# A change to a kernel

A Trainium2 kernel in Tile. Each change is traced through the code before it is run; then its result is given, and at the end why.

## The inputs

From the reference program:

~~~python
D_MODEL = 1024
BATCH = 1
SEQ = 1024
DEPTH = 1
DEC_BATCH = 8
DEC_SEQ = 1
PAST_LEN = 8192
PAGE_SIZE = 128
BRANCH_W = D_MODEL // 2
N_BRANCH = 3
CONV_W = 3
CONV_GROUPS = 8
CHUNK = 128
SGU_HEADS = 8
SGU_HEAD_DIM = BRANCH_W // SGU_HEADS
POOL_WINDOWS = (2, 4, 8, 16)
POOL_GROUPS = len(POOL_WINDOWS)
POOL_GROUP_DIM = BRANCH_W // POOL_GROUPS
POOL_BUF = max(POOL_WINDOWS) - 1
EPS = 1e-6
IN_SIZES = (BRANCH_W, BRANCH_W, BRANCH_W, BRANCH_W,
            BRANCH_W, BRANCH_W, BRANCH_W,
            BRANCH_W, BRANCH_W,
            D_MODEL, D_MODEL, D_MODEL)
IN_COLS = sum(IN_SIZES)
IN_SPLITS = [int(s) for s in np.cumsum(IN_SIZES)[:-1]]
kernel_name = 'hybrid_conv_sgu_pool_decoder_step'
_first_inputs = setup_inputs
_narrow_inputs = setup_inputs
~~~

The reference program's inputs, by name, type and shape:

~~~text
x_prompt: float32 [1, 1024, 1024]
x_sample: float32 [8, 1, 1024]
c_prompt: float32 [1, 1024]
c_sample: float32 [8, 1024]
state_conv: float32 [1, 8, 2, 512]
state_pool: float32 [1, 8, 15, 512]
w_ada: float32 [1, 1024, 3072]
b_ada: float32 [1, 3072]
norm_g: float32 [1, 1024]
w_in: float32 [1, 1024, 7680]
conv_w: float32 [1, 3, 512]
conv_b: float32 [1, 512]
lnv_g: float32 [1, 512]
lnv_b: float32 [1, 512]
sgu_w: float32 [1, 8, 128, 128]
sgu_b: float32 [1, 8, 128]
pool_w: float32 [1, 4, 128, 128]
pool_b: float32 [1, 512]
pool_scale: float32 [1, 512]
w_branch: float32 [1, 3, 512, 1024]
w_out: float32 [1, 1024, 1024]
final_g: float32 [1024]
~~~

## The kernel

This version passes the check below. Parts that the changes do not touch are left out, as marked.

~~~python
from contextlib import ExitStack
import numpy as np
import concourse.bass as bass
import concourse.tile as tile
from concourse import mybir
from concourse._compat import with_exitstack
from concourse.masks import make_identity
F32 = mybir.dt.float32
F32R = mybir.dt.float32r
AF = mybir.ActivationFunctionType
ALU = mybir.AluOpType
AX = mybir.AxisListType
P = 128
D = 1024
W = 512
SEQ = 1024
NS = 8
T = SEQ + NS
CN = 344
NC = T // CN
KD = D // P
KW = W // P
NH = 8
EPS = 1e-6
SLOT = 1040
NSLOT = 47
NG1 = 6
EARLY = 2
HP, HS = SEQ // 2, NS // 2
H = HP + HS
HC = H // 2
GC = ((0, 416, 4), (416, 356, 4), (772, 252, 2), (SEQ, NS, 1))
QC = ((0, 416, 4, None), (416, 360, 4, 96), (776, 256, 2, 252))
OC = ((128, 388, 4), (644, 388, 4), (0, 256, 2))
OE = 128
WIN = (2, 4, 8, 16)
def f32(ap):
    return ap.bitcast(F32)
@with_exitstack
def hybrid_step_kernel(ctx: ExitStack, tc: tile.TileContext, ins, outs):
    nc = tc.nc
    ctx.enter_context(tc.manual_schedule())
    cp = ctx.enter_context(tc.tile_pool(name="const", bufs=1))
    sp = ctx.enter_context(tc.tile_pool(name="slots", bufs=NSLOT))
    sm = ctx.enter_context(tc.tile_pool(name="small", bufs=2))
    pp = ctx.enter_context(tc.tile_pool(name="psum", bufs=8, space=bass.MemoryType.PSUM))
    dp = ctx.enter_context(tc.tile_pool(name="spill", bufs=1, space=bass.MemoryType.DRAM))
    def S(name, cols=SLOT, dt=F32, rows=P):
        return sp.tile([rows, cols], dt, tag="T", name=name)
    def S3(name, a, b, dt=F32):
        return sp.tile([P, a, b], dt, tag="T", name=name)
    def DR(name):
        return dp.tile([P, T], F32, tag=name, name=name)
    def halves(ap):
        return ap.rearrange("p (h t) -> p h t", h=2)
    def samples(ap):
        return halves(ap)[:, :, HP:H]
    def by_half(ap):
        return ap.rearrange("p (h t) -> p h t", h=2)
    def PS(name):
        return pp.tile([P, 512], F32, tag="ps", name=name)
    V, A_, G_, PE, Q = nc.vector, nc.scalar, nc.gpsimd, nc.tensor, nc.sync
    def split(src, hi, lo):
        A_.activation(hi, src, AF.Copy)
        V.tensor_tensor(lo, src, f32(hi), ALU.subtract)
    def newton(r, v, q):
        V.tensor_tensor(q, r, r, ALU.mult)
        V.scalar_tensor_tensor(q, q, -0.5, v, ALU.mult, ALU.mult)
        V.scalar_tensor_tensor(r, q, 1.5, r, ALU.add, ALU.mult)
    def chunk(c):
        return slice(c * CN, (c + 1) * CN)
    pk = cp.tile([P, 8 * 9 + 24 + 16], F32, name="pk")
# ... lines 73 to 77 left out
    ones = cp.tile([P, P], F32, name="ones")
    V.memset(ones, 1.0)
    eps = cp.tile([P, 1], F32, name="eps")
    G_.memset(eps, EPS)
    ident = cp.tile([P, P], F32, name="ident")
    make_identity(nc, ident)
    sel = cp.tile([P, NS], F32, name="sel")
    V.tensor_reduce(sel, ident.rearrange("p (g j) -> p j g", g=4)[:, 0:NS, :], axis=AX.X, op=ALU.add)
    invc = cp.tile([P, 16], F32, name="invc")
    for t in range(16):
        G_.memset(invc[:, t : t + 1], 1.0 / (t + 1))
    sc = cp.tile([P, KD, 32], F32, name="sc")
    V.memset(sc, 0.0)
    warm = cp.tile([P, 1], F32, name="warm")
# ... lines 92 to 94 left out
    b1 = cp.tile([P, KD], F32, name="b1")
    V.tensor_scalar_add(b1, b_ada[:, 8:16], 1.0)
    Ac = cp.tile([P, KD, 9], F32, name="Ac")
    Sc = cp.tile([P, KD, 9], F32, name="Sc")
    gt = cp.tile([P, KD, 9], F32, name="gt")
    hs = cp.tile([P, KD, 32], F32, name="hs")
# ... lines 101 to 104 left out
    xsm = cp.tile([P, KD, NS], F32, name="xsm")
# ... lines 106 to 121 left out
    def load_ada(k):
        t = [S3(f"ada{k}_{h}", 4, 256) for h in range(2)]
        for h in range(2):
            Q.dma_start(t[h], ins["ada"][k, :, 4 * h : 4 * h + 4, :])
        return t
    def load_w1(k):
        t = S(f"w1r{k}", NG1 * P)
        Q.dma_start(t, ins["w1"][k])
        return t
# ... lines 131 to 145 left out
    def add_square(c, k, xk, acc):
        n = QC[c][1]
        if k == 0:
            acc[c] = S(f"sqa{c}", n)
        sq = sm.tile([P, 512], F32, tag="sq", name=f"sq{c}_{k}")[:, :n] if k else acc[c]
        if c == 1:
            A_.activation(sq, xk[k], AF.Square)
        else:
            G_.tensor_tensor(sq, xk[k], xk[k], ALU.mult)
        if k:
            G_.tensor_tensor(acc[c], acc[c], sq, ALU.add)
    def row_sums(ps, sq, n, nb, start, stop):
        bs = n // nb
        for b in range(nb):
            PE.matmul(ps[:bs, b : b + 1], lhsT=sq[:, b * bs : (b + 1) * bs], rhs=ones[:, 0:1], start=start and b == 0,
                      stop=stop, skip_group_check=True)
    def rsqrt_mean(name, ps, n, nb):
        bs = n // nb
        v, r, q = (sm.tile([P, 4], F32, tag=f"rm{i}", name=f"rm{i}{name}")[:bs, :nb] for i in range(3))
        V.tensor_scalar(v, ps[:bs, :nb], 1.0 / D, EPS, ALU.mult, ALU.add)
        A_.activation(r, ps[:bs, :nb], AF.Sqrt, scale=1.0 / D, bias=eps[:bs])
        V.reciprocal(r, r)
        newton(r, v, q)
        dg = S(f"dg{name}", n)
        V.tensor_tensor(dg[:bs].rearrange("p (b t) -> p b t", b=nb),
                        ident[:bs, :bs].rearrange("p (o t) -> p o t", o=1).to_broadcast([bs, nb, bs]),
                        r.rearrange("p (b o) -> p b o", o=1).to_broadcast([bs, nb, bs]), ALU.mult)
        return dg
    def spread(name, dg, n, nb):
        bs = n // nb
        ps = PS(f"sp{name}")
        PE.matmul(ps[:, :n], lhsT=ones[:bs, :], rhs=dg[:bs, :n], start=True, stop=True)
        return ps[:, :n]
    def rstd(c, src):
        n, nb = QC[c][1:3]
        if c:
            ps = PS(f"ss{c}")
            row_sums(ps, src, n, nb, True, True)
            src = ps
        return rsqrt_mean(f"x{c}", src, n, nb)
    def rstd_all(c, dg):
        n, nb = QC[c][1:3]
        ps = spread(f"x{c}", dg, n, nb)
        r = S(f"rB{c}", n)
        A_.activation(r, ps, AF.Copy)
        return r
    def h_norm(c, k):
        m = QC[c][1]
        th = S(f"th{c}_{k}", 2 * m)
        V.tensor_tensor(th[:, :m], xs[c][k], rs_[c], ALU.mult)
        return th
    def h_mod(c, k, th):
        c0, m, _, at_ = QC[c]
        t, h = th[:, :m], th[:, m:]
        if c == 0:
            V.tensor_scalar(h, t, Ac[:, k, 0:1], Sc[:, k, 0:1], ALU.mult, ALU.add)
        else:
            for a, b in ((0, at_), (at_ + HS, m)):
                if a < b:
# ... lines 205 to 211 left out
    def h_lo(c, k, th):
        c0, m = QC[c][:2]
        V.tensor_tensor(hlo[k][:, c0 : c0 + m], th[:, m:], f32(hhi[k][:, c0 : c0 + m]), ALU.subtract)
    def build_h(c, ks):
        th = {}
        n = len(ks)
        for i in range(n + 2):
            if i < n:
                th[i] = h_norm(c, ks[i])
            if 0 <= i - 1 < n:
                h_mod(c, ks[i - 1], th[i - 1])
            if i - 2 >= 0:
                h_lo(c, ks[i - 2], th[i - 2])
    def ada_mm(k, t):
        ps = PS(f"pada{k}")
        for r in range(2):
            for g in range(4):
                kk = 4 * r + g
                PE.matmul(ps[32 * g : 32 * g + 32, :256], lhsT=sc[:, kk, :], rhs=t[r][:, g, :],
                          start=r == 0, stop=r == 1)
        sb = sm.tile([P, 256], F32, tag="adap", name=f"adap{k}")
        A_.activation(sb, ps[:, :256], AF.Copy)
        return sb, ps[:, 256:512]
    def ada_tr(k, sb, ps):
        for h in range(2):
            PE.transpose(ps[:, h * P : (h + 1) * P], sb[:, h * P : (h + 1) * P], ident)
        s = sm.tile([P, 2, 9], F32, tag="adas", name=f"adas{k}")
        V.tensor_reduce(s, ps.rearrange("p (h g j) -> p h j g", h=2, g=4)[:, :, 0:9, :],
                        axis=AX.X, op=ALU.add)
        V.tensor_scalar(Sc[:, k, :], s[:, 0, :], b_ada[:, k : k + 1], None, ALU.add)
        V.tensor_scalar(Ac[:, k, :], s[:, 1, :], b1[:, k : k + 1], norm_g[:, k : k + 1], ALU.add, ALU.mult)
    w1hi, w1lo = [], []
    def split_w1_hi(k):
        w1hi.append(S(f"w1h{k}", NG1 * P, F32R))
        A_.activation(w1hi[k], w1r[k], AF.Copy)
    def split_w1_lo(k):
        w1lo.append(S(f"w1l{k}", NG1 * P, F32R))
        V.tensor_tensor(w1lo[k], w1r.pop(k), f32(w1hi[k]), ALU.subtract)
    def warm_up(n):
        ps = PS("warm") if n else None
        for i in range(n):
            PE.matmul(ps[:, :P], lhsT=ones, rhs=ones, start=True, stop=True)
    warm_up(13)
    x0 = load_x(0)
    Q.dma_start(xsm, ins["xT3"])
    ada = {0: load_ada(0)}
    w1r = {0: load_w1(0)}
# ... lines 259 to 261 left out
    dg0 = rstd(0, ss0)
    sb = {0: ada_mm(0, ada.pop(0))}
    split_w1_hi(0)
    rs_[0] = rstd_all(0, dg0)
    ada_tr(0, *sb[0])
    build_h(0, [0])
    split_w1_lo(0)
    sb[1] = ada_mm(1, ada.pop(1))
    warm_up(5)
    acc1 = [PS(f"g1_{m}") for m in range(NG1)]
    acc_q = {}
    todo = {}
    def at(k, m, f):
        todo.setdefault((k, m), []).append(f)
    slots = [(k, m) for k in range(2, KD) for m in (0, 2, 4)]
    for i in range(KD):
        at(*slots[i + 1], lambda i=i: add_square(1, i, xs[1], acc_q))
        at(5, 3, lambda i=i: add_square(2, i, xs[2], acc_q))
# ... lines 280 to 283 left out
    def mm3(o, k, f, cols, start, stop):
        PE.matmul(o, lhsT=w1hi[k][:, f], rhs=hhi[k][:, cols], start=start, stop=False)
        PE.matmul(o, lhsT=w1hi[k][:, f], rhs=hlo[k][:, cols], start=False, stop=False)
        PE.matmul(o, lhsT=w1lo[k][:, f], rhs=hhi[k][:, cols], start=False, stop=stop)
    for k in range(KD):
        if k + 2 < KD:
# ... lines 290 to 295 left out
        for m in range(NG1):
            f = slice(m * P, (m + 1) * P)
            if m == 0 and k + 1 < KD:
                split_w1_hi(k + 1)
                split_w1_lo(k + 1)
            if m == (k == 0) and k + 1 < KD:
                ada_tr(k + 1, *sb.pop(k + 1))
                build_h(0, [k + 1])
            if m == NG1 // 2:
                if k + 2 < KD:
                    sb[k + 2] = ada_mm(k + 2, ada.pop(k + 2))
            for f_ in todo.get((k, m), ()):
                f_()
            mm3(acc1[m][:, : QC[0][1]], k, f, slice(0, QC[0][1]), k == 0, k == KD - 1)
    jobs = []
    behind = []
    class Job:
        def __init__(self, dma=None, split=None, mm=None, post=None, dur=0.0, ahead=(34.0, 23.0)):
            self.dma, self.split, self.mm, self.post = dma, split, mm, post
            self.dur, self.ahead = dur, ahead
            jobs.append(self)
    def later(cost, f):
        behind.append((cost, f))
    def do_behind(us=None):
        while behind and (us is None or us > 0):
            cost, f = behind.pop(0)
            f()
            if us is not None:
                us -= cost
    def wjob(name, src, parts, kk, rhs, post, share=None, idx=0, ahead=(34.0, 23.0)):
        st = share if share is not None else {}
        def dma():
            if "raw" in st:
                return
            st["raw"] = S(f"{name}r", parts * kk * P)
            Q.dma_start(st["raw"], src)
        def spl():
            if "hi" in st:
                return
            st["hi"] = S(f"{name}h", parts * kk * P, F32R)
            st["lo"] = S(f"{name}l", parts * kk * P, F32R)
            split(st["raw"], st["hi"], st["lo"])
        def mm():
            rhi, rlo = rhs()
            ps = [PS(f"{name}{idx}p{c}") for c in range(NC)]
            for k in range(kk):
                f = slice((idx * kk + k) * P, (idx * kk + k + 1) * P)
                for c in range(NC):
                    PE.matmul(ps[c][:, :CN], lhsT=st["hi"][:, f], rhs=rhi[k][:, chunk(c)], start=k == 0, stop=False)
                for c in range(NC):
                    PE.matmul(ps[c][:, :CN], lhsT=st["hi"][:, f], rhs=rlo[k][:, chunk(c)], start=False, stop=False)
                for c in range(NC):
                    PE.matmul(ps[c][:, :CN], lhsT=st["lo"][:, f], rhs=rhi[k][:, chunk(c)], start=False,
                              stop=k == kk - 1)
            st["ps", idx] = [p[:, :CN] for p in ps]
        Job(dma, spl, mm, lambda: post(st["ps", idx]), dur=kk * NC * 3 * 0.157, ahead=ahead)
    h_ops = lambda: (hhi, hlo)
    n_w = [0]
    def win_job(name, post):
        wjob(name, ins["win"][n_w[0]], 1, KD, h_ops, post)
        n_w[0] += 1
    def evac(dst, ps, func):
        for c in range(NC):
            A_.activation(dst[:, chunk(c)], ps[c], func)
    y_d = {(br, j): DR(f"yd{br}_{j}") for br in range(3) for j in range(KW)}
    sig_d = {(br, m): DR(f"sd{br}_{m}") for br in range(3) for m in range(KD)}
    def finish_y(y, br, j):
        Q.dma_start(y_d[br, j], y)
    tt = {}
    def t_sums(k):
        a, b = S(f"ha{k}", T), S(f"hb{k}", T)
        G_.tensor_tensor(a, f32(hhi[k]), f32(hlo[k]), ALU.add)
        G_.tensor_tensor(b, f32(hhi[k + 4]), f32(hlo[k + 4]), ALU.add)
        if k % 2 == 0:
            tt["f", k // 2] = S3(f"t1f{k}", 2, H)
        t1 = tt["f", k // 2][:, k % 2, :]
        V.tensor_tensor(t1, a[:, H:], a[:, :H], ALU.subtract)
        t3 = b[:, H:]
        V.tensor_tensor(t3, b[:, H:], a[:, H:], ALU.subtract)
        t2 = a[:, :H]
        V.tensor_tensor(t2, t3, a[:, :H], ALU.add)
        t4 = b[:, :H]
        V.tensor_tensor(t4, b[:, :H], t2, ALU.subtract)
        return t3, t2, t4
    def t_split(n, k, t):
        o = tt[n, k] = S3(f"t{n}_{k}", 2, H, F32R)
        split(t, o[:, 0, :], o[:, 1, :])
    def t_jobs(k):
        st = {}
        later(3.0, lambda: st.update(t=t_sums(k)))
        for i, n in enumerate((3, 2, 4)):
            later(0.7, lambda i=i, n=n: t_split(n, k, st["t"][i]))
    def t1_split():
        for k in range(KW):
            split(tt["f", k // 2][:, k % 2, :], hhi[k][:, H:], hlo[k][:, H:])
        del tt["f", 0], tt["f", 1]
    def b_block(n, k, cols):
        if n in ("B11", "T1"):
            c = slice(cols.start + H * (n == "T1"), cols.stop + H * (n == "T1"))
            return hhi[k][:, c], hlo[k][:, c]
        if n in ("B21", "B22"):
            c = slice(cols.start + H * (n == "B22"), cols.stop + H * (n == "B22"))
            return hhi[k + KW][:, c], hlo[k + KW][:, c]
        return tt[n, k][:, 0, cols], tt[n, k][:, 1, cols]
    def pair_jobs(name, n1, n2, post, o1=None, after=None):
        st = {}
        cs = [slice(i * HC, (i + 1) * HC) for i in range(2)]
        def dma():
            for x, n in (("a", n1), ("b", n2)):
                st[x] = S(f"{name}{x}", KD * P)
                Q.dma_start(st[x], ins["win"][n])
        def spl(i, src):
            def f():
                a, b = st["a"], st["b"]
                if i == 1:
                    s = st["s"] = S3(f"{name}s", 2, W)
                    V.tensor_tensor(s[:, 0, :], b[:, :W], b[:, W:], ALU.add)
                    V.tensor_tensor(s[:, 1, :], s[:, 0, :], a[:, :W], ALU.subtract)
                if i == 4:
                    V.tensor_tensor(b[:, :W], a[:, :W], b[:, :W], ALU.subtract)
                if i == 5:
                    V.tensor_tensor(a[:, W:], a[:, W:], st["s"][:, 1, :], ALU.subtract)
                w = st["w", i] = S3(f"{name}w{i}", 2, W, F32R)
                split(src(), w[:, 0, :], w[:, 1, :])
            return f
        def mm(i, bank, blk, start, stop):
            def f():
                w = st["w", i]
                for s in range(2):
                    if start:
                        st[bank, s] = PS(f"{name}{bank}{s}")
                    o = st[bank, s][:, :HC]
                    for k in range(KW):
                        bh, bl = b_block(blk, k, cs[s])
                        f_ = slice(k * P, (k + 1) * P)
                        PE.matmul(o, lhsT=w[:, 0, f_], rhs=bh, start=start and k == 0, stop=False,
                                  skip_group_check=True)
                        PE.matmul(o, lhsT=w[:, 0, f_], rhs=bl, start=False, stop=False, skip_group_check=True)
                        PE.matmul(o, lhsT=w[:, 1, f_], rhs=bh, start=False, stop=stop and k == KW - 1,
                                  skip_group_check=True)
                del st["w", i]
            return f
        def snap(bank, to):
            def f():
                st[to] = S(f"{name}{to}", H)
                for s in range(2):
                    A_.activation(st[to][:, cs[s]], st[bank, s][:, :HC], AF.Copy)
            return f
        def first(half, bank, other):
            def f():
                if "O1" not in st and o1 is None:
                    st["O1"] = S(f"{name}o1", T)
                for s in range(2):
                    ps, x = st[bank, s][:, :HC], st[other][:, cs[s]]
                    if o1 is None:
                        V.tensor_tensor(st["O1"][:, half * H + s * HC : half * H + (s + 1) * HC], ps, x, ALU.add)
                    else:
                        o1(half, s, ps, x)
                    del st[bank, s]
                del st[other]
            return f
        def second():
            st["O2"] = S(f"{name}o2", T)
            for s in range(2):
                V.tensor_tensor(st["O2"][:, H + s * HC : H + (s + 1) * HC], st["B1", s][:, :HC], st["p5"][:, cs[s]],
                                ALU.add)
            del st["p5"]
        def last():
            post(st.pop("O1", None), st.pop("O2"), [st.pop(("B1", s))[:, :HC] for s in range(2)])
            st.clear()
        a = lambda h: (lambda: st["a"][:, h * W : (h + 1) * W])
        b = lambda h: (lambda: st["b"][:, h * W : (h + 1) * W])
        sm_ = lambda h: (lambda: st["s"][:, h, :])
        steps = (
            (a(0), "B1", "B11", True, False, snap("B1", "p1")),
            (sm_(0), "B5", "T1", True, False, snap("B5", "p5")),
            (sm_(1), "B1", 2, False, False, snap("B1", "u2")),
            (a(1), "B2", "B21", True, True, first(0, "B2", "p1")),
            (b(0), "B1", 3, False, False, second),
            (a(1), "B5", "B22", False, True, first(1, "B5", "u2")),
            (b(1), "B1", 4, False, True, last),
        )
        for i, (src, bank, blk, start, stop, do) in enumerate(steps):
            Job(dma if i == 0 else None, spl(i, src), mm(i, bank, blk, start, stop), do, dur=2.85, ahead=(24.0, 6.0))
            if after and i in after:
                after[i]()
    u = [S(f"u{j}", T) for j in range(KW)]
    sgb = [S(f"sgb{j}", T) for j in range(NG1 - KW)]
    def g1_post(c, m, ps):
        c0, n = QC[c][:2]
        if m < KW:
            A_.activation(u[m][:, c0 : c0 + n], ps[:, :n], AF.Gelu_apprx_tanh)
        else:
            A_.activation(sgb[m - KW][:, c0 : c0 + n], ps[:, :n], AF.Silu)
    for m in range(NG1):
        g1_post(0, m, acc1[m])
    def g1_job(c, m0):
        c0, n = QC[c][:2]
        st = {}
        def mm():
            if c == 1:
                if m0 == 2:
                    xs["d2"] = rstd(2, acc_q[2])
                if m0 == 4:
                    rs_[2] = rstd_all(2, xs["d2"])
                    build_h(2, range(KD))
            for m in (m0, m0 + 1):
                st[m] = PS(f"g1_{c}_{m}")
            for k in range(KD):
                for m in (m0, m0 + 1):
                    f = slice(m * P, (m + 1) * P)
                    mm3(st[m][:, :n], k, f, slice(c0, c0 + n), k == 0, k == KD - 1)
        def post():
            for m in (m0, m0 + 1):
                g1_post(c, m, st[m])
            if c == 2 and m0 == 4:
                for j in range(NG1 - KW):
                    later(1.3, lambda j=j: gate_u(j))
        Job(mm=mm, post=post, dur=7.9 if c == 1 else 5.7)
    def gate_u(j):
        V.tensor_tensor(u[j], u[j], sgb[j], ALU.mult)
        sgb[j] = None
    for c in (1, 2):
        for m0 in range(0, NG1, 2):
            g1_job(c, m0)
    bv = {}
    NV = SEQ // P
    vstat = cp.tile([P, NV + 1, 2], F32, name="vstat")
    def bv_dma():
        bv["raw"] = []
        for i in range(4):
            t = S3(f"bvr{i}", 2, W)
            Q.dma_start(t, ins["wbv"][:, 2 * i : 2 * i + 2, :])
            bv["raw"].append(t)
    def bv_split():
        bv["hi"], bv["lo"] = [], []
        for i in range(4):
            bv["hi"].append(S3(f"bvh{i}", 2, W, F32R))
            bv["lo"].append(S3(f"bvl{i}", 2, W, F32R))
            split(bv["raw"][i], bv["hi"][i], bv["lo"][i])
    def bv_dma2():
        bv["g"] = S3("lnv", 2, W)
        Q.dma_start(bv["g"][:, 0, :], ins["lnv_g"].partition_broadcast(P))
        Q.dma_start(bv["g"][:, 1, :], ins["lnv_b"].partition_broadcast(P))
        bv["ws"] = S3("ws", NH, P)
        Q.dma_start(bv["ws"], ins["wsT"])
        G_.affine_select(out=bv["ws"], in_=bv["ws"], pattern=[[0, NH], [1, P]], compare_op=ALU.is_ge,
                         fill=0.0, base=0, channel_multiplier=-1)
        bv["bias"] = S3("sgub", 4, P)
        bv["w00"] = cp.tile([P, 4], F32, name="w00")
        for e in range(2):
            rows = slice(64 * e, 64 * e + 64)
            Q.dma_start(bv["bias"][rows], ins["sgu_b"].rearrange("(g e) t -> e g t", e=2)[e].partition_broadcast(64))
            Q.dma_start(bv["w00"][rows], ins["w00"][e].partition_broadcast(64))
    def bv_job(i):
        st = {}
        c0 = i * P + HS * (i >= NV // 2)
        cols = slice(c0, c0 + P)
        def mm():
            ps = st["ps"] = PS(f"bv{i}")
            for k in range(KD):
                whi, wlo = bv["hi"][k // 2][:, k % 2, :], bv["lo"][k // 2][:, k % 2, :]
                lh, ll = hhi[k][:, cols], hlo[k][:, cols]
                PE.matmul(ps, lhsT=lh, rhs=whi, start=k == 0, stop=False)
                PE.matmul(ps, lhsT=lh, rhs=wlo, start=False, stop=False)
                PE.matmul(ps, lhsT=ll, rhs=whi, start=False, stop=k == KD - 1)
        def post():
            if i % 2 == 0:
                bv["v", i // 2] = S3(f"v{i // 2}", 2, W)
            v_stat(i, bv["v", i // 2][:, i % 2, :], st["ps"], P)
            if i in (3, 7):
                bv["rs", i // 4] = v_rsqrt(i - 3, 4, P)
            if i >= 4:
                v_norm_t(i - 4)
        Job({0: bv_dma2, 2: lambda: small_dma()}.get(i), None, mm, post, dur=5.6, ahead=(6.0, 6.0))
    def v_stat(i, v, ps, n):
        A_.activation(v, ps, AF.Gelu_apprx_tanh)
        b6 = sm.tile([P, 6], F32, tag="bn", name=f"bn{i}")
        V.bn_stats(b6[:n], v)
        V.bn_aggr(vstat[:n, i, :], b6[:n])
    def v_rsqrt(i0, m, n):
        va, rs, q = (sm.tile([P, 4], F32, tag=f"vn{j}", name=f"vn{j}_{i0}")[:n, :m] for j in range(3))
        V.tensor_scalar(va, vstat[:n, i0 : i0 + m, 1], EPS, None, ALU.add)
        A_.activation(rs, va, AF.Sqrt)
        V.reciprocal(rs, rs)
        newton(rs, va, q)
        return rs
    def v_norm(i, v, rs, n):
        V.tensor_scalar(v, v, vstat[:n, i, 0:1], rs, ALU.subtract, ALU.mult)
        V.tensor_tensor(v, v, bv["g"][:n, 0, :], ALU.mult)
        V.tensor_tensor(v, v, bv["g"][:n, 1, :], ALU.add)
    def v_norm_t(i):
        v_norm(i, bv["v", i // 2][:, i % 2, :], bv["rs", i // 4][:, i % 4 : i % 4 + 1], P)
        if i == NV - 1:
            Q.dma_start(outs["v_p"], bv["v", 3][:, 1, :])
    def bvs_mm():
        ps = PS("bvs")
        for r in range(2):
            for g in range(4):
                kk = 4 * r + g
                PE.matmul(ps[32 * g : 32 * g + 32, :], lhsT=hs[:, kk, :], rhs=bv["raw"][kk // 2][:, kk % 2, :],
                          start=r == 0, stop=r == 1)
        bv["vp"] = S("vp", W)
        A_.activation(bv["vp"], ps, AF.Copy)
        bv["raw"] = None
    def bvs_sum():
        bv["ps"] = PS("bvs2")
        PE.matmul(bv["ps"][:NS], lhsT=sel, rhs=bv["vp"], start=True, stop=True)
    def bvs_post():
        bv["vs"] = S("vs", W)[:NS]
        v_stat(NV, bv["vs"], bv["ps"][:NS], NS)
        v_norm(NV, bv["vs"], v_rsqrt(NV, 1, NS), NS)
        Q.dma_start(outs["v_s"], bv["vs"])
    def sgu_job(g):
        st = {}
        def mm():
            for hf in range(2):
                ps = st[hf] = PS(f"mix{g}_{hf}")
                for c in range(4):
                    ch = 4 * hf + c
                    for e in range(2):
                        v = bv["v", ch // 2][:, ch % 2, g * P + 64 * e : g * P + 64 * e + 64]
                        PE.matmul(ps[64 * e : 64 * e + 64, c * P : (c + 1) * P], lhsT=v,
                                  rhs=bv["ws"][:, 2 * g + e, :], start=True, stop=True)
            st["s"] = PS(f"vsT{g}")
            PE.transpose(st["s"][:, :NS], bv["vs"][:, g * P : (g + 1) * P], ident[:NS, :NS])
        def post():
            for hf in range(2):
                m = S(f"mixb{g}_{hf}", 512)
                V.tensor_tensor(m.rearrange("p (c t) -> p c t", c=4), st[hf].rearrange("p (c t) -> p c t", c=4),
                                bv["bias"][:, g : g + 1, :].to_broadcast([P, 4, P]), ALU.add)
                cols = slice(H * hf, H * hf + HP)
                V.tensor_tensor(u[g][:, cols], u[g][:, cols], m, ALU.mult)
            m = sm.tile([P, NS], F32, tag="mixs", name=f"mixs{g}")
            V.tensor_scalar(m, st["s"][:, :NS], bv["w00"][:, g : g + 1], bv["bias"][:, g, 0:1], ALU.mult, ALU.add)
            V.tensor_tensor(samples(u[g]), samples(u[g]), by_half(m), ALU.mult)
            if g < NG1 - KW:
                finish_y(u[g], 1, g)
                u[g] = None
        Job(None, None, mm, post, dur=1.9)
    def bg_job(j):
        def post(ps):
            sgb.append(S(f"sgb{j}", T))
            evac(sgb[j], ps, AF.Silu)
        win_job(f"bg{j}", post)
    def y_b(j):
        gate_u(j)
        finish_y(u[j], 1, j)
        u[j] = None
    pk2 = cp.tile([P, 24], F32, name="pk2")
    stc = cp.tile([P, 4, NS, 2], F32, name="stc")
    stp = cp.tile([P, 4, NS, 15], F32, name="stp")
    cnew_p = cp.tile([P, 4, 2], F32, name="cnew_p")
    cnew_s = cp.tile([P, 4, NS, 2], F32, name="cnew_s")
    pnew_p = cp.tile([P, 4, 15], F32, name="pnew_p")
    pnew_s = cp.tile([P, 4, NS, 15], F32, name="pnew_s")
    conv_w = lambda j, t: pk2[:, 3 * j + t : 3 * j + t + 1]
    conv_b = pk2[:, 12:16]
    pool_b = pk2[:, 16:20]
    pool_s = pk2[:, 20:24]
    def small_dma():
        Q.dma_start(pk2, ins["pk2"])
        Q.dma_start(stc, ins["stc"])
        Q.dma_start(stp, ins["stp"])
        V.tensor_copy(cnew_s[:, :, :, 0], stc[:, :, :, 1])
        V.tensor_copy(pnew_s[:, :, :, 0:14], stp[:, :, :, 1:15])
    def a_pairs(j, n):
        st = {}
# ... lines 664 to 669 left out
            def keep():
                V.tensor_copy(cnew_p[:, j, :], z[:, H + HP - 2 : H + HP])
                V.tensor_copy(cnew_s[:, j, :, 1].rearrange("p (h t) -> p h t", h=2), samples(z))
                st["cv"] = S(f"cv{j}", T)
                V.tensor_scalar(st["cv"], z, conv_w(j, 2), conv_b[:, j : j + 1], ALU.mult, ALU.add)
            def tap(t, s):
                cv = st["cv"]
                zh, ch = halves(z), halves(cv)
                V.scalar_tensor_tensor(ch[:, :, s:HP], zh[:, :, 0 : HP - s], conv_w(j, t), ch[:, :, s:HP], ALU.mult,
                                       ALU.add)
                V.scalar_tensor_tensor(cv[:, H : H + s], z[:, HP - s : HP], conv_w(j, t), cv[:, H : H + s], ALU.mult,
                                       ALU.add)
                V.scalar_tensor_tensor(samples(cv), by_half(stc[:, j, :, t]), conv_w(j, t), samples(cv), ALU.mult,
                                       ALU.add)
# ... lines 684 to 686 left out
        def post_g(ab, ag, ps):
# ... lines 688 to 690 left out
            def gate():
                V.tensor_tensor(ab, ab, st.pop("cv"), ALU.mult)
            def keep():
                V.tensor_tensor(ab, ab, ag, ALU.mult)
                finish_y(ab, 0, j)
                if j == KW - 1:
                    Q.dma_start(outs["conv_p"], cnew_p)
                    Q.dma_start(outs["conv_s"], cnew_s)
# ... lines 699 to 701 left out
    def c_pair(g, n):
        st = {}
        w = WIN[g]
        def o1(half, s, ps, x):
            if "xc" not in st:
                st["xc"] = S(f"xc{g}")
                G_.memset(st["xc"][:, 0:16], 0.0)
                st["xs"] = sm.tile([P, NS], F32, tag="xs", name=f"xs{g}")
            m = HC - HS * s
            c0 = 16 + HP * half + HC * s
            V.tensor_tensor(st["xc"][:, c0 : c0 + m], ps[:, :m], x[:, :m], ALU.add)
            if s:
                V.tensor_tensor(st["xs"][:, HS * half : HS * half + HS], ps[:, m:], x[:, m:], ALU.add)
        def post(_, cg, ps):
            for i in range(2):
                A_.activation(cg[:, i * HC : (i + 1) * HC], ps[i], AF.Silu)
            A_.activation(cg[:, H:], cg[:, H:], AF.Silu)
            st["sg"] = cg
            xc, xs_ = st["xc"], st["xs"]
            box = {"s": xc, "sh": 1}
            def keep():
                V.tensor_copy(pnew_p[:, g, :], xc[:, 16 + SEQ - 15 : 16 + SEQ])
                V.tensor_copy(pnew_s[:, g, :, 14], xs_)
            def double():
                s, sh = box["s"], box["sh"]
                n = S(f"s{g}_{sh}")
                lo = 2 * sh - 1
                V.tensor_tensor(n[:, lo:SLOT], s[:, lo:SLOT], s[:, lo - sh : SLOT - sh], ALU.add)
                box["s"], box["sh"] = n, 2 * sh
            def mean():
                s = box.pop("s")
                pm = st["pm"] = S(f"pm{g}", T)
                V.scalar_tensor_tensor(halves(pm)[:, :, 0:HP], by_half(s[:, 16:SLOT]), 1.0 / w, by_half(xc[:, 16:SLOT]),
                                       ALU.mult, ALU.subtract)
                V.tensor_tensor(pm[:, 0 : w - 1], s[:, 16 : 15 + w], invc[:, 0 : w - 1], ALU.mult)
                V.tensor_tensor(pm[:, 0 : w - 1], pm[:, 0 : w - 1], xc[:, 16 : 15 + w], ALU.subtract)
            def mean_s():
                rd = sm.tile([P, NS], F32, tag="rd", name=f"rd{g}")
                V.tensor_reduce(rd, stp[:, g, :, 16 - w : 15], axis=AX.X, op=ALU.add)
                V.tensor_tensor(rd, rd, xs_, ALU.add)
                V.scalar_tensor_tensor(samples(st["pm"]), by_half(rd), 1.0 / w, by_half(xs_), ALU.mult, ALU.subtract)
                st.pop("xc")
            def split_pm():
                st["hi"] = S(f"pmh{g}", T, F32R)
                st["lo"] = S(f"pml{g}", T, F32R)
                split(st.pop("pm"), st["hi"], st["lo"])
            later(0.3, keep)
            for _ in range(g + 1):
                later(1.3, double)
            later(1.5, mean)
            later(0.5, mean_s)
            later(1.3, split_pm)
        def post_p(ps):
            y = S(f"yc{g}", T)
            for c in range(NC):
                V.tensor_scalar(y[:, chunk(c)], ps[c], pool_b[:, g : g + 1], pool_s[:, g : g + 1], ALU.add, ALU.mult)
            def keep():
                V.tensor_tensor(y, y, st.pop("sg"), ALU.mult)
                finish_y(y, 2, g)
                if g == KW - 1:
                    Q.dma_start(outs["pool_p"], pnew_p)
                    Q.dma_start(outs["pool_s"], pnew_s)
            later(1.3, keep)
        def rhs():
            while "hi" not in st:
                behind.pop(0)[1]()
            return [st["hi"]], [st["lo"]]
        return (f"cx{g}", n, n + 1, post, o1), post_p, rhs
    acc = {}
    mhi, mlo = {}, {}
    def split_merged(m):
        mhi[m] = S(f"mh{m}", T, F32R)
        mlo[m] = S(f"ml{m}", T, F32R)
        split(acc.pop(m), mhi[m], mlo[m])
    def gate_pair(br, i, n):
        def post(g0, g1, ps):
            for c in range(2):
                A_.activation(g1[:, c * HC : (c + 1) * HC], ps[c], AF.Sigmoid)
            A_.activation(g1[:, H:], g1[:, H:], AF.Sigmoid)
            A_.activation(g0, g0, AF.Sigmoid)
            Q.dma_start(sig_d[br, 2 * i], g0)
            Q.dma_start(sig_d[br, 2 * i + 1], g1)
        return f"g{br}_{i}", n, n + 1, post
    yhi, ylo = {}, {}
    def merge_jobs(n, br):
        share = {}
        ys = {}
        def y_dma():
            do_behind()
            for j in range(KW):
                ys[j] = S(f"yr{br}_{j}", T)
                Q.dma_start(ys[j], y_d[br, j])
        def y_split():
            for j in range(KW):
                yhi[br, j] = S(f"yh{br}_{j}", T, F32R)
                ylo[br, j] = S(f"yl{br}_{j}", T, F32R)
                split(ys.pop(j), yhi[br, j], ylo[br, j])
        Job(y_dma, y_split, ahead=(20.0, 8.0))
        for m in range(KD):
            st = {}
            def s_dma(st=st, m=m):
                st["s"] = S(f"sig{br}_{m}", T)
                Q.dma_start(st["s"], sig_d[br, m])
            def post_p(ps, st=st, m=m):
                s = st.pop("s")
                if n == 0:
                    a = acc[m] = S(f"acc{m}", T)
                    for c in range(NC):
                        V.tensor_tensor(a[:, chunk(c)], ps[c], s[:, chunk(c)], ALU.mult)
                else:
                    for c in range(NC):
                        V.tensor_tensor(s[:, chunk(c)], ps[c], s[:, chunk(c)], ALU.mult)
                    V.tensor_tensor(acc[m], acc[m], s, ALU.add)
                if n == 2 and m < EARLY:
                    split_merged(m)
            if m % 2 == 0:
                share = {}
            Job(s_dma, ahead=(11.0, 0.0))
            wjob(f"p{br}_{m // 2}", ins["wbr"][br, m // 2], 2, KW,
                 lambda: ([yhi[br, j] for j in range(KW)], [ylo[br, j] for j in range(KW)]),
                 post_p, share, m % 2, ahead=(14.0, 9.0))
    def gate_job(b):
        st = {}
        def dma():
            st["raw"] = [S3(f"gr{b}_{i}", 2, 512) for i in range(4)]
            for i in range(4):
                Q.dma_start(st["raw"][i], ins["ada_g"][:, 2 * i : 2 * i + 2, 512 * b : 512 * b + 512])
        def mm():
            ps = PS(f"pg{b}")
            for r in range(2):
                for g in range(4):
                    kk = 4 * r + g
                    PE.matmul(ps[32 * g : 32 * g + 32, :], lhsT=sc[:, kk, :], rhs=st["raw"][kk // 2][:, kk % 2, :],
                              start=r == 0, stop=r == 1)
            st["p"] = S(f"gp{b}", 512)
            A_.activation(st["p"], ps, AF.Copy)
            st["raw"] = None
        def mm2():
            ps = PS(f"pgt{b}")
            for i in range(4):
                PE.transpose(ps[:, i * P : (i + 1) * P], st["p"][:, i * P : (i + 1) * P], ident)
            s = sm.tile([P, 4, 9], F32, tag="gs", name=f"gs{b}")
            V.tensor_reduce(s, ps.rearrange("p (f g j) -> p f j g", f=4, g=4)[:, :, 0:9, :], axis=AX.X, op=ALU.add)
            bg = b_ada[:, 16 + 4 * b : 20 + 4 * b].rearrange("p (f o) -> p f o", o=1)
            V.tensor_tensor(gt[:, 4 * b : 4 * b + 4, :], s, bg.to_broadcast([P, 4, 9]), ALU.add)
        Job(dma=dma, mm=mm, dur=2.0, ahead=(12.0, 0.0))
        return lambda: Job(mm=mm2, dur=0.5)
    Job(bv_dma, bv_split, bvs_mm, dur=2.0, ahead=(12.0, 6.0))
    for i in range(NV):
        bv_job(i)
    jobs[-3].post, p_ = (lambda p=jobs[-3].post: (p(), t_jobs(0))), None
    bg_job(NG1 - KW)
    jobs[-1].post = lambda p=jobs[-1].post: (v_norm_t(4), v_norm_t(5), v_norm_t(6), v_norm_t(7), p(), t_jobs(1))
    Job(mm=bvs_sum, post=bvs_post, dur=1.0)
    bg_job(NG1 - KW + 1)
    jobs[-1].post = lambda p=jobs[-1].post: (p(), t_jobs(2), t_jobs(3))
    for g in range(KW):
        sgu_job(g)
        if g >= NG1 - KW:
            jobs[-1].post = lambda p=jobs[-1].post, g=g: (p(), later(1.3, lambda: y_b(g)))
    Job(mm=lambda: t1_split())
    n_w[0] = NG1 - KW
    pairs = []
    for j in range(KW):
        pairs += [(x, None) for x in a_pairs(j, 2 + 4 * j)]
    cj = [c_pair(g, 34 + 2 * g) for g in range(KW)]
    gates = [gate_pair(1, i, 18 + 2 * i) for i in range(KW)] + [gate_pair(0, i, 26 + 2 * i) for i in range(KW)]
    gates += [gate_pair(2, i, 42 + 2 * i) for i in range(KW)]
    pw = {}
    for g in range(KW):
        pairs.append((cj[g][0], None))
        def pw_job(g=g):
            wjob("pw", ins["pw"], 4, 1, cj[g][2], cj[g][1], pw, g, ahead=(14.0, 6.0))
        pairs.append((gates.pop(0), {4: pw_job}))
    pairs += [(x, None) for x in gates]
    for args, after in pairs:
        pair_jobs(*args, after=after)
    merge_jobs(0, 1)
    g2 = [gate_job(0)]
    g2.append(gate_job(1))
    merge_jobs(1, 0)
    for f in g2:
        f()
    merge_jobs(2, 2)
    wo_h, wo_l, xr, oacc = {}, {}, {}, {}
    def split_part(m, cols):
        split(acc[m][:, cols], mhi[m][:, cols], mlo[m][:, cols])
    def split_first(m):
        if m >= EARLY:
            mhi[m] = S(f"mh{m}", T, F32R)
            mlo[m] = S(f"ml{m}", T, F32R)
            split_part(m, slice(0, H))
    def split_rest(m):
        if m >= EARLY:
            split_part(m, slice(H, T))
            del acc[m]
    def o_mm3(o, f, k, cols, start, stop):
        w = slice(f * P, (f + 1) * P)
        PE.matmul(o, lhsT=wo_h[k][:, w], rhs=cols(mhi[k]), start=start, stop=False)
        PE.matmul(o, lhsT=wo_h[k][:, w], rhs=cols(mlo[k]), start=False, stop=False)
        PE.matmul(o, lhsT=wo_l[k][:, w], rhs=cols(mhi[k]), start=False, stop=stop)
    def o_cols(c, ap):
        if c < len(OC) - 1:
            return ap[:, OC[c][0] : OC[c][0] + OC[c][1]]
        return halves(ap)[:, :, 0:OE]
    def o_like(c, ap):
        return ap if c < len(OC) - 1 else by_half(ap)
    def o_job(k):
        st = {}
        def dma():
            st["raw"] = S(f"wor{k}", D)
            Q.dma_start(st["raw"], ins["wo"][k])
        def spl():
            wo_h[k] = S(f"woh{k}", D, F32R)
            wo_l[k] = S(f"wol{k}", D, F32R)
            split(st.pop("raw"), wo_h[k], wo_l[k])
            if k == 1:
                split_first(EARLY)
        def mm():
            if k + EARLY + 1 < KD:
                split_first(k + EARLY + 1)
            for f in range(KD):
                if k == 0:
                    oacc[f] = PS(f"o0_{f}")
                o_mm3(oacc[f][:, : OC[0][1]], f, k, lambda x: o_cols(0, x), k == 0, k == KD - 1)
        def post():
            for f in (2 * k - 4, 2 * k - 3):
                if 0 <= f < KD:
                    xr[f] = S(f"xr{f}", T)
                    Q.dma_start(halves(xr[f])[:, :, 0:HP], by_half(ins["xf"][f, :, 0:SEQ]))
                    Q.dma_start(samples(xr[f]), by_half(ins["xf"][f, :, SEQ:T]))
            split_rest(k)
        Job(dma, spl, mm, post, dur=4.3, ahead=(16.0, 9.5))
    for k in range(KD):
        o_job(k)
    at_us = [0.0]
    for j in jobs:
        at_us.append(at_us[-1] + j.dur)
    ahead = {"dma": 0, "split": 0}
    def run_ahead(i, what, n):
        while ahead[what] < len(jobs):
            j = ahead[what]
            if j > i and at_us[j] - at_us[i] > jobs[j].ahead[n]:
                return
            ahead[what] += 1
            if f := getattr(jobs[j], what):
                f()
    for i, job in enumerate(jobs):
        run_ahead(i, "dma", 0)
        run_ahead(i, "split", 1)
        if job.mm:
            job.mm()
        do_behind(0.45 * job.dur)
        if job.post:
            job.post()
    ssq, yz = {}, {}
    def o_post(c, f, ps):
        n = OC[c][1]
        x = o_cols(c, xr[f])
        ps = o_like(c, ps)
        if c < len(OC) - 1:
            m = n - HS
            V.scalar_tensor_tensor(x[:, :m], ps[:, :m], gt[:, f, 0:1], x[:, :m], ALU.mult, ALU.add)
            t = sm.tile([P, HS], F32, tag="gx", name=f"gx{f}")
            V.tensor_tensor(t, ps[:, m:n], gt[:, f, 1 + HS * c : 1 + HS * c + HS], ALU.mult)
            V.tensor_tensor(x[:, m:], x[:, m:], t, ALU.add)
        else:
            V.scalar_tensor_tensor(x, ps, gt[:, f, 0:1], x, ALU.mult, ALU.add)
        if c == len(OC) - 1 and f in (4, 5):
            yz[f] = S(f"yz{f}", n)
            G_.tensor_scalar(o_like(c, yz[f]), x, final_g[:, f : f + 1], None, ALU.mult)
        if f == 0:
            ssq[c] = S(f"ssq{c}", n)
            A_.activation(o_like(c, ssq[c]), x, AF.Square)
        else:
            sq = sm.tile([P, 512], F32, tag="sq", name=f"osq{c}_{f}")[:, :n]
            A_.activation(o_like(c, sq), x, AF.Square)
            if f < KD - 1:
                V.tensor_tensor(ssq[c], ssq[c], sq, ALU.add)
            else:
                ssq[c] = ssq[c], sq
    def o_norm(c):
        c0, n, nb = OC[c]
        ps = PS(f"ss_o{c}")
        row_sums(ps, ssq[c][0], n, nb, True, False)
        row_sums(ps, ssq[c][1], n, nb, False, True)
        ssq[c] = rsqrt_mean(f"o{c}", ps, n, nb)
    def o_out(c):
        c0, n, nb = OC[c]
        r = spread(f"o{c}", ssq.pop(c), n, nb)
        if c < len(OC) - 1:
            t0 = c0 - HS * c
# ... lines 994 to 1001 left out
        for f0 in (0, 2, 4, 6):
            yo = S3(f"yo{f0}", 2, n)
            for f in range(f0, f0 + 2):
                y = yo[:, f - f0, :]
                if f in yz:
                    G_.tensor_tensor(y, yz[f], rc, ALU.mult)
                else:
                    V.scalar_tensor_tensor(by_half(y), o_cols(c, xr[f]), final_g[:, f : f + 1], by_half(rc), ALU.mult,
                                           ALU.mult)
# ... lines 1011 to 1013 left out
    for f in range(KD):
        o_post(0, f, oacc.pop(f))
    for c in range(1, len(OC)):
        n = OC[c][1]
# ... lines 1018 to 1028 left out
def kernel(x_prompt, x_sample, c_prompt, c_sample, state_conv, state_pool, w_ada, b_ada, norm_g, w_in, conv_w,
# ... lines 1030 to 1040 left out
    def cols(v):
        return v.reshape(-1, P).T
# ... lines 1043 to 1045 left out
    def tiles(c0, n):
        return wk[:, :, c0 : c0 + n * P].reshape(KD, P, n, P).transpose(2, 1, 0, 3)
    off = {n: 512 * i for i, n in enumerate(("ab", "ac", "ah", "ag", "bu", "bv", "bg", "cx", "cg"))}
    off |= {"ma": 4608, "mb": 5632, "mc": 6656}
    t = {n: tiles(off[n], 4) for n in ("ab", "ac", "ah", "ag", "bg", "cx", "cg")}
    t |= {n: tiles(off[n], 8) for n in ("ma", "mb", "mc")}
    order = [t["bg"][j] for j in range(NG1 - KW, KW)]
    for j in range(KW):
        order += [t["ac"][j], t["ah"][j], t["ab"][j], t["ag"][j]]
# ... lines 1055 to 1060 left out
    arrays = {
# ... lines 1062 to 1068 left out
        "w1": np.concatenate([wk[:, :, off["bu"] : off["bu"] + W],
                              wk[:, :, off["bg"] : off["bg"] + NG1 * P - W]], 2),
        "win": np.stack(order).reshape(len(order), P, KD * P),
        "wbv": wk[:, :, off["bv"] : off["bv"] + W].transpose(1, 0, 2),
        "wbr": w_branch.reshape(3, KW, P, 4, 2, P).transpose(0, 3, 2, 4, 1, 5).reshape(3, 4, P, 2 * KW * P),
# ... lines 1074 to 1081 left out
    }
    arrays |= {f"xT{i}": xk[c0 : c0 + n].transpose(2, 1, 0) for i, (c0, n, _) in enumerate(GC)}
    arrays = {f"in_{n}": asc(a) for n, a in arrays.items()}
    shapes = {"y": (KD, P, T), "conv_p": (P, 4, 2), "conv_s": (P, 4, NS, 2), "pool_p": (P, 4, 15),
              "pool_s": (P, 4, NS, 15), "v_p": (P, W), "v_s": (NS, W)}
    nc = _bacc.Bacc("TRN2", target_bir_lowering=False, num_devices=1)
    ins = {n[3:]: nc.dram_tensor(n, a.shape, mybir.dt.from_np(a.dtype), kind="ExternalInput").ap()
           for n, a in arrays.items()}
    outs = {n: nc.dram_tensor(f"out_{n}", s, F32, kind="ExternalOutput").ap() for n, s in shapes.items()}
    with tile.TileContext(nc) as tc:
        hybrid_step_kernel(tc, ins, outs)
    r = _run(nc, [arrays], core_ids=[0]).results[0]
    r = {n: r[f"out_{n}"] for n in shapes}
# ... lines 1095 to 1106 left out
~~~

## The check

Each version is built for the chip and then run in the instruction-level simulator with its race detector on. The run must end, and the outputs must be finite and agree with the reference within bounds. A version can fail by a data race, a semaphore race, a deadlock, NaN or inf, wrong values, a read of memory that it has not written, or a refusal by the build. The simulator fills memory that was never written with NaN and refuses most reads of bytes that still belong to an earlier tile. Tile gives a tile its slot at its first write; tiles of one tag take their slots in the order in which the code first writes them, while other ready work may be reordered; a deadlock over slots is found when the kernel is built. The race detector takes semaphore waits and drains, with what follows from them, as order. Queue order serves between TensorE's matmuls and transposes, except in the row-tile case below; on another engine it does not order a compute instruction's write after an earlier compute instruction's read, whatever the distance. It also counts as data races, when nothing orders them, two engines on one PSUM bank and 32-partition quadrant, reads included; two matmuls from different row tiles of one tiling mode into one bank and quadrant; and two Pool instructions in which different Q7 cores both read or both write the same 16 partitions, the cores being counted from each operand's start partition. A wait on an engine's compute instruction covers its earlier compute instructions. Most reads of SBUF or PSUM bytes last written under another tensor's name are refused, padding included.

## Change 1, to the kernel above

~~~diff
--- before.py
+++ after.py
@@ -397,30 +397,30 @@
             c = slice(cols.start + H * (n == "B22"), cols.stop + H * (n == "B22"))
             return hhi[k + KW][:, c], hlo[k + KW][:, c]
         return tt[n, k][:, 0, cols], tt[n, k][:, 1, cols]
-    def pair_jobs(name, n1, n2, post, o1=None, after=None):
+    def pair_jobs(name, n1, n2, post, o1=None, after=None, early_b21=False):
         st = {}
         cs = [slice(i * HC, (i + 1) * HC) for i in range(2)]
         def dma():
             for x, n in (("a", n1), ("b", n2)):
                 st[x] = S(f"{name}{x}", KD * P)
                 Q.dma_start(st[x], ins["win"][n])
-        def spl(i, src):
+        def spl(blk, src):
             def f():
                 a, b = st["a"], st["b"]
-                if i == 1:
+                if blk == "T1":
                     s = st["s"] = S3(f"{name}s", 2, W)
                     V.tensor_tensor(s[:, 0, :], b[:, :W], b[:, W:], ALU.add)
                     V.tensor_tensor(s[:, 1, :], s[:, 0, :], a[:, :W], ALU.subtract)
-                if i == 4:
+                if blk == 3:
                     V.tensor_tensor(b[:, :W], a[:, :W], b[:, :W], ALU.subtract)
-                if i == 5:
+                if blk == "B22":
                     V.tensor_tensor(a[:, W:], a[:, W:], st["s"][:, 1, :], ALU.subtract)
-                w = st["w", i] = S3(f"{name}w{i}", 2, W, F32R)
+                w = st["w", blk] = S3(f"{name}w{blk}", 2, W, F32R)
                 split(src(), w[:, 0, :], w[:, 1, :])
             return f
-        def mm(i, bank, blk, start, stop):
+        def mm(bank, blk, start, stop):
             def f():
-                w = st["w", i]
+                w = st["w", blk]
                 for s in range(2):
                     if start:
                         st[bank, s] = PS(f"{name}{bank}{s}")
@@ -433,7 +433,7 @@
                         PE.matmul(o, lhsT=w[:, 0, f_], rhs=bl, start=False, stop=False, skip_group_check=True)
                         PE.matmul(o, lhsT=w[:, 1, f_], rhs=bh, start=False, stop=stop and k == KW - 1,
                                   skip_group_check=True)
-                del st["w", i]
+                del st["w", blk]
             return f
         def snap(bank, to):
             def f():
@@ -466,7 +466,7 @@
         a = lambda h: (lambda: st["a"][:, h * W : (h + 1) * W])
         b = lambda h: (lambda: st["b"][:, h * W : (h + 1) * W])
         sm_ = lambda h: (lambda: st["s"][:, h, :])
-        steps = (
+        steps = [
             (a(0), "B1", "B11", True, False, snap("B1", "p1")),
             (sm_(0), "B5", "T1", True, False, snap("B5", "p5")),
             (sm_(1), "B1", 2, False, False, snap("B1", "u2")),
@@ -474,9 +474,11 @@
             (b(0), "B1", 3, False, False, second),
             (a(1), "B5", "B22", False, True, first(1, "B5", "u2")),
             (b(1), "B1", 4, False, True, last),
-        )
+        ]
+        if early_b21:
+            steps.insert(1, steps.pop(3))
         for i, (src, bank, blk, start, stop, do) in enumerate(steps):
-            Job(dma if i == 0 else None, spl(i, src), mm(i, bank, blk, start, stop), do, dur=2.85, ahead=(24.0, 6.0))
+            Job(dma if i == 0 else None, spl(blk, src), mm(bank, blk, start, stop), do, dur=2.85, ahead=(24.0, 6.0))
             if after and i in after:
                 after[i]()
     u = [S(f"u{j}", T) for j in range(KW)]
@@ -816,10 +818,10 @@
                     split_merged(m)
             if m % 2 == 0:
                 share = {}
-            Job(s_dma, ahead=(11.0, 0.0))
+            Job(s_dma, ahead=(17.0, 0.0))
             wjob(f"p{br}_{m // 2}", ins["wbr"][br, m // 2], 2, KW,
                  lambda: ([yhi[br, j] for j in range(KW)], [ylo[br, j] for j in range(KW)]),
-                 post_p, share, m % 2, ahead=(14.0, 9.0))
+                 post_p, share, m % 2, ahead=(18.0, 12.0))
     def gate_job(b):
         st = {}
         def dma():
@@ -872,10 +874,11 @@
         pairs.append((cj[g][0], None))
         def pw_job(g=g):
             wjob("pw", ins["pw"], 4, 1, cj[g][2], cj[g][1], pw, g, ahead=(14.0, 6.0))
-        pairs.append((gates.pop(0), {4: pw_job}))
+        pairs.append((gates.pop(0), None))
+        pairs.append((gates.pop(0), {0: pw_job}))
     pairs += [(x, None) for x in gates]
-    for args, after in pairs:
-        pair_jobs(*args, after=after)
+    for i, (args, after) in enumerate(pairs):
+        pair_jobs(*args, after=after, early_b21=i == 0)
     merge_jobs(0, 1)
     g2 = [gate_job(0)]
     g2.append(gate_job(1))
@@ -941,10 +944,13 @@
     def run_ahead(i, what, n):
         while ahead[what] < len(jobs):
             j = ahead[what]
-            if j > i and at_us[j] - at_us[i] > jobs[j].ahead[n]:
+            f = getattr(jobs[j], what)
+            if f and j > i and at_us[j] - at_us[i] > jobs[j].ahead[n]:
                 return
+            if what == "split":
+                run_ahead(j, "dma", 0)
             ahead[what] += 1
-            if f := getattr(jobs[j], what):
+            if f:
                 f()
     for i, job in enumerate(jobs):
         run_ahead(i, "dma", 0)
~~~

### Trace

1. The hunks in order.
- `pair_jobs` gains `early_b21`; `spl` and `mm` key the weight tile `st["w", ...]` and the in-place updates of `a`, `b`, `s` by `blk` instead of `i`. Tag "T".
- `del st["w", blk]`: same rekeying.
- `steps` becomes a list; with `early_b21` the B21 step moves from index 3 to 1. PSUM tag "ps", banks B1, B2, B5, tile `p1`.
- `merge_jobs`: `s_dma` lead 11 to 17, weight leads (14, 9) to (18, 12). Tag "T", DRAM `sig_d`, `wbr`.
- `pairs`: two gate pairs follow each c pair; `pw_job` comes after step 0 of the second one.
- `run_ahead`: a job without a function no longer stops the scan; the split scan calls `run_ahead(j, "dma", 0)` first.
The deciding lines of `a_pairs`, `post_z` and `post_g` are partly left out.

2. Rekeying. The blocks are B11, T1, 2, B21, 3, B22, 4: seven distinct keys. Old index 1 was T1, index 4 was block 3, index 5 was B22. In the default order the three conditions fire at the same steps, so pairs 1 to 23 trace the same instructions.

3. Pair 0 order: B11, B21, T1, 2, 3, B22, 4. Does a split read a half already overwritten? B21 splits `a[:, W:]`, which is first rewritten at B22, step 5. T1 builds `s` from `b` and `a[:, :W]`; `b[:, :W]` is rewritten at block 3, step 4. The post `first(0, "B2", "p1")` needs `p1`, which `snap("B1", "p1")` writes at step 0. `first(1, "B5", "u2")` at step 5 needs `u2` from step 3. Every operand exists before its reader. B2 opens with `start` on its own PS tiles while B1 holds two: four banks, then B2 is dropped before B5 opens. Peak is lower than the former six.

4. Pair order. `gates` holds 12 entries; the loop pops 2 × 4 = 8, and 4 remain for `pairs +=`. The total is 8 + 4 + 8 + 4 = 24 pairs, as before. The last four are gates 8 to 11, branch 2. `pw_job` for g runs after c pair g's post; `rhs` pops `behind` until `"hi" in st`. One B1 group (2 banks) is open, and `NC` = 1032/344 = 3 more make 5 of 8. The shared `pw` dict loads once for g = 0.

5. The new scan. With `what == "split"` at position j, the stop test is skipped when `f` is None. The call `run_ahead(j, "dma", 0)` then measures the DMA lead from `at_us[j]`, not from the current job i. So DMAs now run ahead by their own lead plus the split scan's lead. Jobs with no split are passed at any distance.

6. First trip, i = 0. Jobs 0 to 5 are g1 jobs with no dma or split, at 0, 7.9, 15.8, 23.7, 29.4, 35.1. Job 6 (bv) is at 40.8, with leads (12, 6). The dma scan passes 0 to 5 and stops at 6, since 40.8 > 12. The split scan passes 0 to 5. At j = 5, 40.8 − 35.1 = 5.7 ≤ 12, so `bv_dma` is traced at i = 0. Job 7 (bv 0) is at 42.8, and 7.7 > 6 stops it. Four `bvr` tiles are thus first written before job 0's matmuls; formerly that happened at i = 4.

7. Does that exceed 47 slots? The printed lines give `hhi`, `hlo` 16, `w1hi`, `w1lo` 16, `u` 4, `sgb` 2: 38. At m0 = 4 of c = 1, `rs_[2]` and up to three `th` tiles join, with `acc_q[2]`, `dg` and `xs[2]` before that. How `xs[2]` is held is in `load_x`, left out. With four `bvr` the printed count reaches about 46. These tiles are read only at job 6, behind matmuls that need the `th` tiles. The total cannot be closed, and it sits at the limit.

8. At i = 5, 5.7 ≤ 6 admits job 6's split. The scan then passes jobs 7 to 14 (no split) up to bg job 15 at 42.8 + 8 × 5.6 = 87.6. This traces `bv_dma2` (3 tiles), `small_dma`, and at j = 11 (65.2, gap 22.4 ≤ 34) the bg2 raw weights. The second bg job is at 87.6 + 11.3 + 1.0 = 99.9; at j = 12 (70.8, gap 29.1) its raw tile is traced too. All of this precedes job 5's mm, which still reads `w1hi`, `w1lo` and h. Live together: h 16, w1 16, `u` 4, `sgb` 2, `bvr` 4, `bvh`/`bvl` 8, `bv_dma2` 3, bg raws 2 = 55.

9. Does 55 force a cycle? In the passing order job 6's split is also traced at i = 5, and the count there is 16 + 16 + 6 + 4 + 8 = 50 > 47. That resolves because job 5's matmuls need no new "T" tile: they finish, release the 16 w1 tiles, and the waiting writes proceed. Of the five extra tiles, the two bg raws wait likewise on the sync queue. One new neighbour appears: `G_.affine_select` and two `V.tensor_copy` in `small_dma` wait on the DMAs of their inputs. Job 5's release needs only TensorE, and PSUM for job 5 needs only work of earlier jobs, traced earlier. This spot resolves; after release the count is 39 plus four v tiles.

10. SGU region. Jobs there have no split. Second bg at 99.9, sgu jobs from 111.2 to 118.8, pair 0 at 118.8. Pair 0's DMA comes once the scan passes 99.9 (gap 18.9 ≤ 24), at i ≤ 12, adding two tiles for the whole bv tail. At i = 15 to 17: h 16, `u` 4, four v, `lnv`, `ws`, `sgub`, `sgb` 2 to 4, `vp`, `vs`, bg hi/lo 4, pair 2, and the t tiles (`ha`, `hb`, `t1f`, twelve splits by the end). With h, `tt` 14, `u`, v, three bv tiles, `sgb` and `mixb` the sum is 16 + 14 + 4 + 4 + 3 + 2 + 2 = 45, and the pair's 2 plus its first split tile make 48. Some v and `u` tiles release during the sgu jobs, so the peak is near 47.

11. DRAM order in the merge phase. Is `sig_d[1, m]` read before it is written? Branch 1 gates are entries 0 to 3, finished during g = 1. `y_dma` calls `do_behind()` with lead 20 + up to 8; `y_d[1, j]` was written in the sgu phase or in pair 0's first steps. Branch 2's first `s_dma` follows two merges of 8 × 5.65 = 45 each, and its lead is 17 + 12 = 29, so the last gate post precedes it. `y_d[2, 3]` comes from `pw_job` 3, four pairs earlier. No read precedes its write.

12. Merge-phase slots. `y_dma` (4 tiles) is now traced up to 28 before the end of the pairs, instead of 20. Sig tiles come 29 ahead (about five live, formerly two) and raw weights 30 ahead. At the end of the pairs: h 16, `tt` 12, the pair's `a`, `b`, `s`, three w, `p5`, `u2`, O1, O2 about 9, `yr` 4 then `yh`/`yl` 8, sig 5, raw 2 to 3. That is 37 + 4 + 8 + 5 + 3 = 57, less released pair tiles. The prefetched tiles release only in merge jobs, while the last pair still needs new w and O2 tiles, which are traced after them. First writes of one tag keep code order, so those would wait on slots that only later jobs free: with 28 fixed, 8 y, 5 sig, 2 raw = 43, four remain for a pair needing about seven.

13. Weighing. Values, PSUM flags and DRAM order close in steps 2 to 4 and 11. The slot pressure of steps 7, 10 and 12 stays open, and step 12 goes over 47 with releases that depend on later jobs. The forecast is a deadlock over "T" slots, found at build; a pass is possible if the estimates run high.

Verdict before the run: it deadlocks (chance of passing: 27 in 100).

### Result

The version deadlocked.

~~~text
DeadlockException: Deadlock detected!
Tile th2_2_979 (needed by I-980, InstTensorTensor from kernel.py::195) is waiting for a slot of tag 'T' of pool 'slots' (bufs=47); all of that tag's slots are held by bvr0_840, bvr1_842, bvr2_844, bvr3_846, hhi0_114, hhi1_115, hhi2_116, hhi3_117, hhi4_118, hhi5_119, hhi6_120, hhi7_121, hlo0_122, hlo1_123, hlo2_124, hlo3_125, hlo4_126, hlo5_127, hlo6_128, hlo7_129, rB2_968, sgb0_824, sgb1_825, th2_0_970, th2_1_972, u0_820, u1_821, u2_822, u3_823, w1h0_231, w1h1_279, w1h2_337, w1h3_395, w1h4_450, w1h5_509, w1h6_574, w1h7_657, w1l0_248, w1l1_281, w1l2_339, w1l3_397, w1l4_452, w1l5_511, w1l6_576,  [cut]
If the tiles on a line above must be live at the same time, raise bufs= for their tag or give some of them another tag.
  line 1097, in kernel: with tile.TileContext(nc) as tc:
~~~

## Trying a fix

Steps 6 and 7 locate it: `th2_2_979` finds none of the 47 slots free while `bvr0_840`, `bvr1_842`, `bvr2_844` and `bvr3_846` hold four. The nested `run_ahead(j, "dma", 0)` is at fault; DMA leads must count from the current job `i`.

~~~diff
--- before.py
+++ after.py
@@ -948,6 +948,4 @@
             if f and j > i and at_us[j] - at_us[i] > jobs[j].ahead[n]:
                 return
-            if what == "split":
-                run_ahead(j, "dma", 0)
             ahead[what] += 1
             if f:
~~~

`bv_dma` returns to i = 4, after job 3 traced the `th` writes. No split overtakes its DMA: each printed split lead is at most its job's DMA lead, and no earlier DMA blocks it. Skipping empty jobs, `early_b21` and the longer merge leads stay. Recounted peaks are about 45 of 47 in the bv jobs and 43 in the gate pairs. The left-out `a_pairs` lines and the SGU region remain the risk, but a pass is likely. Chance of passing: 80 in 100.

The patched version passed the check.

The run confirms that without the nested call the build ends and the check passes; it was not run on a chip. The patch cures the fault and gives up only the stacked DMA lead. Empty jobs are still passed, and `early_b21` and the merge leads stay. "after job 3 traced the `th` writes" is false: they are traced in job 2 (c = 1, m0 = 4).

## Why change 1 failed

The deciding rule comes from the message: tiles of one tag that are live together must fit in `bufs`. `build_h` traces its third `h_norm` before its first `h_lo`, so three `th` tiles overlap. The w1 tiles free only after job 5, which needs this h, and `bvr` only after `bvs_mm` in job 6. Before the change the load came after `build_h`, whose peak was then 44.

On a chip. The build stops while the instructions are being ordered, so no program exists and nothing reaches a chip.

The trace in hindsight. The forecast of a deadlock came true, but step 13 ranked step 12's merge-phase overflow first, while the build stopped in job 2. Step 12's stacked leads are absent from the patched version; whether they deadlock was not run. Step 7's 46 is right, but it stayed open on the left-out `load_x`; the message implies two more holders, making 48. Step 6, "At j = 5": `bv_dma` fires at j = 4 (gap 11.4). Step 8, "at j = 11 (65.2, gap 22.4": the first bg raw tile comes at j = 9 (54.0, gap 33.6 ≤ 34). Step 10, "once the scan passes 99.9 (gap 18.9": pair 0's DMA comes at j = 16 (98.9, gap 19.9 ≤ 24), at i = 11. Steps 11 and 12 understate the stacked lead of 29: after an admitted weight split the scan also passes the next `s_dma` job, which has no split and lies 5.65 further on. Step 11, "lead 20 + up to 8", and step 12, "up to 28 before the end of the pairs": for the first merge the lead is at most 26, because the split scan reaches only 6 ahead in the pair and `pw` jobs before it. Steps 10 and 12 rested on estimated counts.

To carry over. When a change to prefetch logic moves a load earlier in a shared-tag pool, recount the live tiles at the first tight spot between the new load point and the old one. Check whether the prefetched tiles free only after work that itself needs a new slot.
